# A change to a kernel

A Trainium2 kernel in Tile for eight cores. Each change is traced through the code before it is run; then its result is given, and at the end why.

## The inputs

From the reference program:

~~~python
D_MODEL = 1024
BATCH = 1
SEQ = 512
DEPTH = 2
CTX_LEN = 256
GRID_W = 64
N_HEADS = 16
N_KV_HEADS = 4
HEAD_DIM = 64
GROUP = N_HEADS // N_KV_HEADS
WINDOW = 128
BLOCK = 128
ROPE_BASE = 10000.0
ROPE_AXIS_DIM = HEAD_DIM // 2
GLA_HEADS = 4
GLA_DK = (D_MODEL // 2) // GLA_HEADS
GLA_DV = D_MODEL // GLA_HEADS
GLA_RANK = 16
GLA_NORMALIZER = 16.0
GLA_CHUNK = 64
D_FF = 4 * D_MODEL
N_MOD = 6
EPS = 1e-6
ATT_Q = N_HEADS * HEAD_DIM
ATT_KV = N_KV_HEADS * HEAD_DIM
GLA_K = GLA_HEADS * GLA_DK
GLA_V = GLA_HEADS * GLA_DV
IN_SIZES = (ATT_Q, ATT_KV, ATT_KV, GLA_K, GLA_K, GLA_V, GLA_V, 2 * GLA_RANK, D_MODEL, D_MODEL)
D_IN = ATT_Q + 2 * ATT_KV + 2 * GLA_K + 2 * GLA_V + 2 * GLA_RANK + 2 * D_MODEL
kernel_name = "hybrid_gqa_gla_prefix_dit"
NEG = -1e30
_drawn_inputs = setup_float32
def setup_float32(seed: int = 0) -> dict:
    key = jax.random.key(0)
    ks = jax.random.split(key, 20)
    nrm = lambda k, shape, s: jax.random.normal(k, shape, dtype=jnp.float32) * s
    D = D_MODEL
    return {
        "x": nrm(ks[0], (BATCH, SEQ, D), 1.0),
        "c": nrm(ks[1], (BATCH, D), 1.0),
        "ctx": nrm(ks[2], (BATCH, CTX_LEN, D), 1.0),
        "c_ctx": nrm(ks[3], (D,), 1.0),
        "w_mod": nrm(ks[4], (DEPTH, D, N_MOD * D), 0.5 * D ** -0.5),
        "b_mod": nrm(ks[5], (DEPTH, N_MOD * D), 0.02),
        "g_norm1": 1.0 + nrm(ks[6], (DEPTH, D), 0.1),
        "w_in": nrm(ks[7], (DEPTH, D, D_IN), D ** -0.5),
        "q_gain": 1.0 + nrm(ks[8], (DEPTH, HEAD_DIM), 0.1),
        "k_gain": 1.0 + nrm(ks[9], (DEPTH, HEAD_DIM), 0.1),
        "sink": nrm(ks[10], (DEPTH, N_HEADS), 0.5),
        "w_decay": nrm(ks[11], (DEPTH, 2, GLA_RANK, GLA_K), GLA_RANK ** -0.5),
        "b_decay": nrm(ks[12], (DEPTH, 2, GLA_K), 0.5),
        "gla_gain": 1.0 + nrm(ks[13], (DEPTH, GLA_DV), 0.1),
        "w_branch_attn": nrm(ks[14], (DEPTH, ATT_Q, D), ATT_Q ** -0.5),
        "w_branch_gla": nrm(ks[15], (DEPTH, GLA_V, D), GLA_V ** -0.5),
        "w_out": nrm(ks[16], (DEPTH, D, D), D ** -0.5),
        "g_norm2": 1.0 + nrm(ks[17], (DEPTH, D), 0.1),
        "w_ff1": nrm(ks[18], (DEPTH, D, D_FF), D ** -0.5),
        "w_ff2": nrm(ks[19], (DEPTH, D_FF, D), D_FF ** -0.5),
    }
def setup_float32(seed=0):
    import zlib
    import numpy as np
    out = dict(_drawn_inputs(seed))
    spreads = {}
    factors = {'q_gain': 8.0, 'k_gain': 8.0, 'sink': 8.0, 'gla_gain': 3.615}
    for name, (base, spread) in spreads.items():
        noise = np.random.default_rng([zlib.crc32(name.encode()), seed]).standard_normal(out[name].shape)
        drawn = base * np.exp(spread * noise) if base else spread * noise
        out[name] = jnp.asarray(drawn.astype(out[name].dtype))
    for name, factor in factors.items():
        out[name] = (out[name] * factor).astype(out[name].dtype)
    return out
def setup_inputs():
    return {k: jnp.asarray(v).astype(jnp.bfloat16) for k, v in setup_float32(0).items()}
~~~

## The kernel

This version passes the check below. Parts that the changes do not touch are left out, as marked.

~~~python
import heapq
import random
import ml_dtypes
import numpy as np
import concourse.bass as bass
from concourse import mybir
from concourse.kernels.custom_comms.mesh import tile_mesh_allgather_device, tile_mesh_alltoall_device
BF = mybir.dt.bfloat16
F16 = mybir.dt.float16
F32 = mybir.dt.float32
AF = mybir.ActivationFunctionType
ALU = mybir.AluOpType
AX = mybir.AxisListType
GROUPS = [list(range(8))]
EPS = 1e-6
ALL8 = ("core_a", "core_b", "hbm")
def input_shard_spec():
    return {
        "c": (None, ALL8),
        "c_ctx": (ALL8,),
        "w_mod": (None, ALL8, None),
        "gla_gain": (None, "hbm"),
        "sink": (None, ALL8),
# ... lines 24 to 31 left out
def make_consts():
    i = np.arange(128)
    same = (i[:, None] // 64) == (i[None, :] // 64)
    ident = np.eye(128, dtype=np.float32)
    tri_f = ((i[:, None] <= i[None, :]) & same).astype(np.float32)
    tri_b = ((i[:, None] >= i[None, :]) & same).astype(np.float32)
    neg = np.float32(-1e30)
    q, k = i[:, None], i[None, :]
    ms = np.concatenate([np.where(k >= q, 0, neg), np.where(k <= q, 0, neg)], 1)
    mt = np.concatenate([np.where(q >= k, 0, neg), np.where(q <= k, 0, neg)], 1)
    tok = np.arange(512)
    inv = (np.float32(10000.0) ** (-np.arange(16, dtype=np.float32) * np.float32(2.0) / np.float32(32))).astype(np.float32)
    cos = np.zeros((512, 64), np.float32)
    sin = np.zeros((512, 64), np.float32)
    for a, pos in enumerate((tok // 64, tok % 64)):
        ang = pos.astype(np.float32)[:, None] * inv[None, :]
        c, s = np.cos(ang), np.sin(ang)
        cos[:, a * 32:a * 32 + 32] = np.concatenate([c, c], 1)
        sin[:, a * 32:a * 32 + 32] = np.concatenate([-s, s], 1)
    cos = cos.reshape(4, 128, 64).transpose(1, 0, 2).reshape(128, 256)
    sin = np.tile(sin.reshape(4, 128, 1, 64), (1, 1, 3, 1)).transpose(1, 0, 2, 3).reshape(128, 768)
    c16 = np.concatenate([ident, tri_f, tri_b, cos, sin], 1).astype(np.float16)
    cb = np.concatenate([ident, tri_f, tri_b, ms, mt], 1).astype(ml_dtypes.bfloat16)
    return np.ascontiguousarray(c16), np.ascontiguousarray(cb)
class Planner:
    TRIES = 0
    SYNC = mybir.DependencyInfo(mybir.DependencyClass.Sync, mybir.DependencyReason.DATA)
    NOSYNC = mybir.DependencyInfo(mybir.DependencyClass.NoSync, mybir.DependencyReason.DATA)
    SIZE = {BF: 2, F16: 2, F32: 4, mybir.dt.int32: 4, mybir.dt.uint32: 4}
    def __init__(self, tc):
        self.tc, self.nc = tc, tc.nc
        self.slots, self.extra, self.psum = {}, [], set()
    def tile(self, t, pool, tag, bufs, psum=False):
        name = t[:].tensor.name
        self.slots.setdefault((pool, tag), (bufs, []))[1].append(name)
        if psum:
            self.psum.add(name)
        return t
    def dep(self, later, earlier):
        self.tc.add_manual_dep(later.ins, earlier.ins.name, self.SYNC, reason="plan")
        self.extra.append((later.ins.name, earlier.ins.name))
    def regions(self, args):
        out = []
        for a in args:
            ap = getattr(a, "bass_ap", None)
            if ap is None or not hasattr(a, "ap"):
                continue
            name = ap.tensor.name
            sz = self.SIZE.get(a.dtype, 4)
            pat = [tuple(x) for x in ap.ap]
            off = ap.offset if isinstance(ap.offset, int) else None
            n = 1
            for st, c in pat[1:]:
                n *= c
            if off is None or pat[0][0] <= 0:
                out.append((name, 0, 128, 0, 1 << 30, n, sz))
                continue
            row = pat[0][0]
            c0 = off % row
            ext = sum(st * (c - 1) for st, c in pat[1:]) + 1
            out.append((name, off // row, off // row + pat[0][1], c0 * sz, (c0 + ext) * sz, n, sz))
        return out
    def cost(self, i, kind, rd, wr):
        n = max([r[5] for r in wr + rd] or [1])
        if kind == "InstMatmult":
            return wr[0][5] * (2 if any(r[6] == 4 for r in rd) else 1)
        if "DMACopy" in kind:
            return 60
        if i.engine == mybir.EngineType.Activation:
            return 45 + 0.86 * n + (140 if len(rd) > 1 and n > 16 else 0)
        ps = any(r[0] in self.psum and r[6] == 4 for r in rd)
        wide = ps or any(r[6] == 4 for r in rd if r[5] > 1)
        if kind == "InstMemset":
            return 20 + n * 0.6
        if i.engine == mybir.EngineType.Pool:
            return 345 + 160 * n
        if kind == "InstReciprocal":
            return 62 + 6.4 * n
        if "is_scalar_tensor_tensor=True" in i.concise():
            return 130 + 1.04 * n
        if kind in ("InstTensorTensor", "InstTensorReduce"):
            return 65 + n * (1.05 if wide or kind == "InstTensorReduce" else 0.53)
        return 65 + n * (1.05 if ps else 0.8 if wide else 0.5)
    def run(self):
        E = mybir.EngineType
        L = []
        for i in self.nc.cur_bb.bb.instructions:
            k = type(i).__name__
            if i.engine in (E.PE, E.DVE, E.Activation, E.SP, E.Pool) and (
                    k.startswith("Inst") and k not in ("InstRegisterAlu", "InstTensorLoad")):
                L.append((i, k))
        N = len(L)
        pred = [dict() for _ in range(N)]
        index = {i.name: x for x, (i, _) in enumerate(L)}
        acc, used = {}, {}
        dur, lat, eng, net = [0.0] * N, [0.0] * N, [None] * N, [0.0] * N
        trig, table = {}, [None] * N
        tokens, waits, sem, frac = {}, [], None, [1.0] * N
        for x, (i, k) in enumerate(L):
            rd, wr = self.regions(i.ins), self.regions(i.outs)
            eng[x] = i.engine
            if k.startswith("InstRemoteDMA"):
                ready = {r[0] for r in rd} == {r[0] for r in wr}
                dur[x] = 60 if ready else 120
                if ready:
                    rd, lat[x] = [], 650
                    trig[wr[0][0]] = x
                    sem = i.concise().split("remote_sem_name=")[1].split()[0]
                    for w in (tokens.get(sem), waits[-8] if len(waits) >= 8 else None):
                        if w is not None:
                            pred[x][w] = 1
                else:
                    b = max(r[5] * r[6] for r in wr) * 128
                    net[x], lat[x] = b / 360.0, 1500
                    for r in wr:
                        if r[0] in trig:
                            pred[x][trig[r[0]]] = 1
            elif k == "InstRemoteWaitInc":
                dur[x] = 0
                tokens[sem] = x
                waits.append(x)
            elif "DMACopy" in k:
                dur[x], lat[x] = 60 if i.engine != E.Pool else 550, 1250
                r = (wr or rd)[0]
                run = 2 * 64 if not rd or not wr else 512
                b = r[5] * r[6] * (r[2] - r[1])
                net[x] = b / 330.0
            else:
                dur[x] = self.cost(i, k, rd, wr)
                if i.engine == E.PE:
                    frac[x] = min(r[2] - r[1] for r in rd) / 128
                lat[x] = {E.PE: 170, E.DVE: 130, E.Activation: 190, E.Pool: 150}[i.engine]
            if k == "InstActivation":
                f = i.concise().split("ActivationFunctionType.")[1].split()[0]
                table[x] = 1 if f == "Softplus" else 0 if f in ("Exp", "Tanh") else None
            for w, rs in ((0, rd), (1, wr)):
                for r in rs:
                    for (y, yw, p0, p1, b0, b1) in acc.get(r[0], ()):
                        if y != x and r[0] in self.psum and eng[y] == eng[x]:
                            pred[x].setdefault(y, 2 if not (w or yw) else 1)
                        elif (w or yw or r[0] in self.psum) and y != x:
                            if r[0] in self.psum or (p0 < r[2] and r[1] < p1 and b0 < r[4] and r[3] < b1):
                                pred[x][y] = 1
            for w, rs in ((0, rd), (1, wr)):
                for r in rs:
                    acc.setdefault(r[0], []).append((x, w, r[1], r[2], r[3], r[4]))
                    used.setdefault(r[0], []).append(x)
        for bufs, names in self.slots.values():
            for n in range(bufs, len(names)):
                old, new = used.get(names[n - bufs], []), used.get(names[n], [])
                for y in new:
                    for z in old:
                        if z != y:
# ... lines 185 to 191 left out
        for x in range(N):
            if eng[x] == E.SP or (eng[x] == E.Activation and "DMACopy" in L[x][1]):
                if (eng[x], "q") in last:
                    pred[x][last[eng[x], "q"]] = 2
                last[eng[x], "q"] = x
        engs = [E.PE, E.DVE, E.Activation, E.SP, E.Pool]
        ei = [engs.index(e) for e in eng]
        dma = ["DMACopy" in k for _, k in L]
        succ = [[] for _ in range(N)]
        for x in range(N):
            for y, k in pred[x].items():
                assert y < x, (L[x][0].name, L[y][0].name)
                succ[y].append((x, k))
        self.graph = (N, pred, succ, dur, lat, net, ei, table, frac, dma)
        tail = [0.0] * N
        for x in range(N - 1, -1, -1):
            m = 0 if succ[x] else net[x] + lat[x]
            for y, k in succ[x]:
                far = 0 if k == 2 else net[x] + lat[x] if net[x] or ei[x] != ei[y] else 60 * (ei[x] > 0)
                m = max(m, far + tail[y])
            tail[x] = m + dur[x] * (0.51 if ei[x] == 0 else 1)
        rng = random.Random(3)
        size = 12
        off = [0.0] * (N // size + 1)
        self.total, order = self.schedule(tail)
        for _ in range(self.TRIES):
            new = list(off)
            for g in rng.sample(range(len(off)), len(off) // 15):
                new[g] += rng.gauss(0, 1500)
            total, o = self.schedule([tail[x] + new[x // size] for x in range(N)])
            if total <= self.total:
                self.total, order, off = total, o, new
        for e in range(3):
            o = [x for x in order if ei[x] == e and L[x][1] != "InstRemoteWaitInc"]
            for a, b in zip(o, o[1:]):
                self.tc.add_manual_dep(L[b][0], L[a][0].name, self.NOSYNC, reason="plan order")
    def schedule(self, prio):
        N, pred, succ, dur, lat, net, ei, table, frac, dma = self.graph
        need = [len(p) for p in pred]
        at = [0.0] * N
        free, qfree = [0.0] * 5, [0.0] * 5
        fut, rdy = [[] for _ in range(5)], [[] for _ in range(5)]
        cur, netfree, tick, seen, streak = 0, 0.0, 0, 0, 0
        order = []
        for x in range(N):
            if not need[x]:
                heapq.heappush(fut[ei[x]], (0.0, x))
        for _ in range(N):
            t = 1e18
            for i in range(5):
                if rdy[i] or fut[i]:
                    s = free[i] if rdy[i] else max(free[i], fut[i][0][0])
                    if s < t:
                        t, e = s, i
            f, r = fut[e], rdy[e]
            while f and f[0][0] <= t + 1e-9:
                x = heapq.heappop(f)[1]
                heapq.heappush(r, (-prio[x], x))
            pick = r[0]
            if table[pick[1]] not in (None, cur):
                same = [v for v in r if table[v[1]] in (None, cur)]
                if same and min(same)[0] < pick[0] + 4000:
                    pick = min(same)
            if pick is r[0]:
                heapq.heappop(r)
            else:
                r.remove(pick)
                heapq.heapify(r)
            x = pick[1]
            d = dur[x]
            if e == 0:
                while (t + 8600) // 3413.3 > tick:
                    tick += 1
                    streak = streak + 1 if seen >= 3060 else 0
                    seen = 0
                d = max(d / (1.2, 2.4, 1.95)[min(streak, 2)] + 1, 26)
                seen += dur[x] * frac[x]
            if table[x] not in (None, cur):
                cur = table[x]
                d += 1283
            free[e] = end = t + d
            if net[x]:
                s = max(end + (1050 if dma[x] else 300), netfree, qfree[e] if dma[x] else 0)
                netfree = end = s + net[x]
                if dma[x]:
                    qfree[e] = max(end, s + 720)
            done = end + lat[x]
            order.append(x)
            for y, k in succ[x]:
                c = t + d if k == 2 else done if net[x] or ei[y] != e else t + d + (60 if e else 0)
                at[y] = max(at[y], c)
                need[y] -= 1
                if not need[y]:
                    heapq.heappush(fut[ei[y]], (at[y], y))
        return max(free), order
class Stream:
    def __init__(self, name, T, v):
        self.name, self.T, self.v = name, T, v
        self.nt, self.nch = T // 128, T // 64
        self.subs = [self]
    def sub(self, t):
        n = self.nt // len(self.subs)
        return self.subs[t // n], t % n
def kernel(tc, ins, outs):
    from contextlib import ExitStack
    with ExitStack() as es:
        build(tc, ins, outs, es)
def build(tc, ins, outs, es):
    nc = tc.nc
    PE, V, S, SP = nc.tensor, nc.vector, nc.scalar, nc.sync
# ... lines 302 to 306 left out
    pss = es.enter_context(tc.psum_pool(name="pss", bufs=3))
    ppo = es.enter_context(tc.psum_pool(name="ppo", bufs=1))
    pst = es.enter_context(tc.psum_pool(name="pst", bufs=2))
    plan = Planner(tc)
    pid_sp = nc.sync.partition_id()
    pid_v = nc.vector.partition_id()
    pid_s = nc.scalar.partition_id()
    def scoped(fn):
        def run(*a, **k):
            tag = "".join(x.name for x in a if isinstance(x, Stream))
            lay = "".join(str(x) for x in a[:1] if isinstance(x, int))
            with nc.named_scope(fn.__name__ + lay + tag):
                return fn(*a, **k)
        return run
    def T_(pool, shape, dt, name, bufs=None, tag=None):
        kw = {}
        if bufs:
            kw["bufs"] = bufs
        return plan.tile(pool.tile(shape, dt, name=name, tag=tag or name, **kw), id(pool), tag or name, bufs or 1)
    def mm_tile(shape=None, dt=F32):
        return plan.tile(psm.tile(shape or [128, 512], dt, name="mm", tag="mm"), "psm", "mm", 2, True)
    def sc_tile(shape=None, dt=F32):
        return plan.tile(pss.tile(shape or [128, 512], dt, name="sc", tag="sc"), "pss", "sc", 3, True)
    def tp_tile(shape=None, dt=F32):
        return plan.tile(pst.tile(shape or [128, 512], dt, name="tp", tag="tp"), "pst", "tp", 2, True)
    X = Stream("x", 512, 0)
    C = Stream("c", 256, 1)
    X.subs = [Stream("x0", 256, 0), Stream("x1", 256, 0)]
    SUBS = [C] + X.subs
    SH = Stream("s", 256, 0)
# ... lines 337 to 348 left out
    GP = nc.gpsimd
    S.dma_start(out=cvec[:, 0:1], in_=ins["c"].rearrange("o p -> p o"))
    S.dma_start(out=cvec[:, 1:2], in_=ins["c_ctx"].rearrange("(p o) -> p o", o=1))
    def load_rows(l, q):
        q.dma_start(out=rows[l][0:48, :], in_=ins["b_mod"][l].rearrange("(j p) -> j p", p=128))
        q.dma_start(out=rows[l][48:56, :], in_=ins["g_norm1"][l].rearrange("(j p) -> j p", p=128))
        q.dma_start(out=rows[l][56:64, :], in_=ins["g_norm2"][l].rearrange("(j p) -> j p", p=128))
    load_rows(0, GP)
    xf = {C: T_(ap_, [128, 2, 1024], BF, "xfc", tag="Ac"), X: T_(wp, [128, 4, 1024], BF, "w2")}
    SP.dma_start(out=cbf[:, 0:128], in_=nc.inline_tensor(tbf, name="ctb")[:, 0:128])
    for t in range(2):
        SP.dma_start(out=xf[C][:, t, :], in_=ins["ctx"][0, t * 128:(t + 1) * 128, :])
    loads = []
    lim = [3]
    SYNC = mybir.DependencyInfo(mybir.DependencyClass.Sync, mybir.DependencyReason.DATA)
    NOSYNC = mybir.DependencyInfo(mybir.DependencyClass.NoSync, mybir.DependencyReason.DATA)
    def wload(out, in_, after=None):
        i = SP.dma_start(out=out, in_=in_)
        if after is not None:
            plan.dep(i, after)
        if len(loads) >= lim[0]:
            plan.dep(i, loads[-lim[0]])
        loads.append(i)
    wmod, wtok, wfe, wa, wb, wo, w1, w2 = ({} for _ in range(8))
    def load_mod(l, js):
        for j in js:
            wmod[l, j] = T_(wp, [128, 1024], BF, "wmod", bufs=6)
            wload(wmod[l, j][:], ins["w_mod"][l][:, j * 1024:(j + 1) * 1024])
    def load_tok(l):
        src = ins["w_in"][l].rearrange("(k p) c -> p k c", p=128)
        wtok[l] = T_(wp, [128, 8, 416], BF, "wtok")
        kv = pid_sp // 2
        for o, n, off in ((0, 128, pid_sp * 128), (128, 64, kv * 64 + 1024), (192, 32, 4608), (224, 64, kv * 64 + 1280),
                          (288, 128, pid_sp * 128 + 2560)):
            wload(out=wtok[l][:, :, o:o + n], in_=src[:, :, bass.ds(off, n)])
    def load_feat(l, after=None):
        src = ins["w_in"][l].rearrange("(k p) c -> p k c", p=128)
        wfe[l] = T_(wp, [128, 5, 8, 128], BF, "wfe")
        kv = pid_sp // 2
        offs = (kv * 128 + 1536, kv * 128 + 2048, pid_sp * 128 + 3584, pid_sp * 128 + 4640, pid_sp * 128 + 5664)
        for j in (1, 0, 2, 3, 4):
            for k in ((0, 8),) if l == 0 else ((0, 4), (4, 8)):
                wload(out=wfe[l][:, j, k[0]:k[1]], in_=src[:, k[0]:k[1], bass.ds(offs[j], 128)], after=after)
    def load_rest(l):
        for d, nm, key in ((wa, "wa", "w_branch_attn"), (wb, "wb", "w_branch_gla"), (wo, "wo", "w_out")):
            d[l] = T_(wp, [128, 8, 128], BF, nm)
            src = ins[key][l].rearrange("(k p) c -> p k c", p=128)
            for k in (0, 4):
                wload(out=d[l][:, k:k + 4], in_=src[:, k:k + 4])
        w1[l] = T_(wp, [128, 8, 512], BF, "w1")
        src = ins["w_ff1"][l].rearrange("(k p) c -> p k c", p=128)
        for k in range(0, 8, 2):
            wload(out=w1[l][:, k:k + 2], in_=src[:, k:k + 2])
        w2[l] = T_(wp, [128, 4, 1024], BF, "w2")
        src = ins["w_ff2"][l].rearrange("(k p) c -> p k c", p=128)
        for k in range(4):
            wload(out=w2[l][:, k:k + 1], in_=src[:, k:k + 1])
# ... lines 406 to 423 left out
    def after(i, anchor):
        return i
    def late_rows():
        load_rows(1, SP)
        SP.dma_start(out=gg[:], in_=ins["gla_gain"].rearrange("l p -> p l"))
        V.tensor_scalar(out=gainh[:], in0=gg[:], scalar1=0.5, scalar2=None, op0=ALU.mult)
        vec_cols(1)
    def layer_consts(l, anchor):
        class Q:
            def __init__(self, e):
                self.e = e
            def __getattr__(self, k):
                return lambda *a, **kw: after(getattr(self.e, k)(*a, **kw), anchor)
        CQ, V = Q(GP if l == 0 else SP), Q(nc.vector)
# ... lines 438 to 472 left out
    def vec_cols(l):
        pv = tp_tile([128, 64], BF)
        PE.transpose(pv[:], rows[l][:], idb[0:64, 0:64])
        V.tensor_copy(out=cols[l][:], in_=pv[:])
# ... lines 477 to 486 left out
    def compute_mod(l, js):
        with nc.named_scope(f"mod{l}"):
            n = len(js)
            pm = tp_tile([128, n, 8, 2])
            for a, j in enumerate(js):
                for e in range(8):
                    PE.matmul(pm[:, a, e, :], wmod[l, j][:, e * 128:(e + 1) * 128], sc[:], start=True, stop=True)
            snd = T_(cst, [128, n * 16], F32, f"ms{l}{js[0]}", tag="ms")
            V.tensor_copy(out=snd[:], in_=pm[:].rearrange("p a e v -> p (a e v)"))
            rcv = T_(tp_, [128, 8, n * 16], F32, "mr") if l or js[0] else T_(ap_, [128, 8, n * 16], F32, "mr0", tag="Yx1")
            allgather(rcv[:], snd[:], SH)
            return rcv
    def mod_sum(l, js, rcv):
        with nc.named_scope(f"mod{l}"):
            n, j0 = len(js), js[0]
            al = allm[l][:, j0:j0 + n].rearrange("p j e v -> p (j e) v")
            tot = T_(cst, [128, n * 8, 2], F32, f"mt{l}{j0}", tag="mt")
            V.tensor_reduce(out=tot[:].rearrange("p a v -> p (a v)"), in_=rcv[:].rearrange("p r f -> p f r"), axis=AX.X, op=ALU.add)
            V.tensor_tensor(out=al, in0=tot[:], in1=cols[l][:, j0 * 8:(j0 + n) * 8].unsqueeze(2).to_broadcast([128, n * 8, 2]), op=ALU.add)
            for j in js:
                if j in (1, 4):
                    g = cols[l][:, 48 + 8 * (j // 3):56 + 8 * (j // 3)].unsqueeze(2).to_broadcast([128, 8, 2])
                    V.scalar_tensor_tensor(out=allm[l][:, j], in0=allm[l][:, j], scalar=1.0, in1=g, op0=ALU.add, op1=ALU.mult)
                elif j == 2:
                    V.tensor_scalar(out=allm[l][:, j], in0=allm[l][:, j], scalar1=0.5, scalar2=None, op0=ALU.mult)
            if l == 1 or j0 > 0:
                V.tensor_copy(out=own[l][:, j0:j0 + n].unsqueeze(2), in_=allm[l][:, j0:j0 + n, bass.ds(pid_v, 1), :])
    def M(l, s, j):
        return own[l][:, j, s.v:s.v + 1]
    xT = {}
    def residual():
        for s in SUBS:
            big, t0 = (C, 0) if s is C else (X, 2 * X.subs.index(s))
            p = tp_tile([128, s.T], BF)
            for t in range(2):
                PE.transpose(p[:, t * 128:(t + 1) * 128], xs[big][:, t0 + t, :], idb)
            xT[s] = T_(ap_, [128, s.T], F32, "xT" + s.name, bufs=2)
            V.tensor_copy(out=xT[s][:], in_=p[:])
    def exchange(out, in_, stream, **pat):
        wait_ns = 1500 if out.shape[-1] * out.shape[1] < 512 else 3000
        with tc.collective(replica_groups=GROUPS, shared_outs=[out], sems=1, stream=stream) as cc:
            inc = cc.remote_dma_broadcast_einops(out, in_, remote_sem=cc.sems[0], **pat)
            cc.wait_inc(cc.sems[0], inc, acquire=[out], expected_ns=wait_ns)
    def allgather(out, in_, s):
        exchange(out, in_, s.name, repeat="R p f -> S p R f")
    def alltoall(out, in_, s):
        exchange(out, in_, s.name, rearrange="R p S f -> S p R f")
    def rows_bcast(rstd, s):
        pb = tp_tile([128, s.T])
        for t in range(s.nt):
            PE.matmul(pb[:, t * 128:(t + 1) * 128], rstd[:, t:t + 1].to_broadcast([128, 128]), idf[:], start=True, stop=True)
        return pb
    def tok_stats(s, sq, name):
        pq = tp_tile([128, s.nt])
        for t in range(s.nt):
            PE.matmul(pq[:, t:t + 1], sq[:, t * 128:(t + 1) * 128], ones[:, 0:1], start=True, stop=True)
        ssm = T_(tp_, [128, s.nt], F32, "ssm" + s.name, bufs=2)
        V.tensor_copy(out=ssm[:], in_=pq[:])
        sse = T_(tp_, [128, 8, s.nt], F32, "sse" + s.name, bufs=2)
        allgather(sse[:], ssm[:], s)
        return sse
    def norm_sq(s, x):
        sq = T_(tp_, [128, s.T], BF, "sq" + s.name)
        S.activation(out=sq[:], in_=x[:], func=AF.Square, scale=1.0 / 32)
        return sq
# ... lines 552 to 661 left out
    def att_out(l, s, QT, mk, us):
        mxs, kls = mk
        res = {}
        for u in us:
# ... lines 666 to 668 left out
            V.tensor_tensor(out=mx[:, 0], in0=mx[:, 0], in1=skb, op=ALU.max)
            if s is X:
                V.tensor_tensor(out=mx[:, 0], in0=mx[:, 0], in1=mx[:, 1], op=ALU.max)
            V.tensor_scalar(out=nm[:], in0=mx[:, 0], scalar1=-1.0, scalar2=None, op0=ALU.mult)
            V.tensor_tensor(out=mx[:, 2], in0=nm[:], in1=skb, op=ALU.add)
# ... lines 674 to 680 left out
            po = plan.tile(ppo.tile([128, 4, 128], F32, name="po", tag="po"), "ppo", "po", 1, True)
            for bb in range(2):
                b = s.subs.index(u) * 2 + bb
                kts = kls[b]
                PT = T_(tp_, [128, 6, 256], BF, "PT", bufs=2)
                for i in range(0, len(kts), 2):
                    grp = kts[i:i + 2]
                    p = sc_tile([128, 2, 256])
                    for g, (ks, t) in enumerate(grp):
                        m = None
                        if ks is X and t == b - 1:
                            m = mT[0]
                        if ks is X and t == b + 1:
                            m = mT[1]
                        PE.matmul(p[:, g, :], KT[ks][:, t * 128:(t + 1) * 128], QT[:, b].rearrange("p h q -> p (h q)"), start=True, stop=(m is None))
                        if m is not None:
                            PE.matmul(p[:, g, :].rearrange("p (h q) -> p h q", h=2), idb, m.unsqueeze(1).to_broadcast([128, 2, 128]), start=False, stop=True)
                    S.activation(out=PT[:, i:i + len(grp), :], in_=p[:, 0:len(grp), :], func=AF.Exp, scale=0.125)
                for hh in range(2):
                    for i, (ks, t) in enumerate(kts):
                        PE.matmul(po[:, 2 * bb + hh, 0:65], PT[:, i, hh * 128:(hh + 1) * 128], VG[ks][:, t, 63:128], start=(i == 0), stop=(i == len(kts) - 1))
            rc = T_(tp_, [128, 4], F32, "rc", bufs=2)
            V.tensor_tensor(out=rc[:].unsqueeze(2), in0=po[:, :, 0:1], in1=esk[:].rearrange("p b h -> p (b h)").unsqueeze(2), op=ALU.add)
            V.reciprocal(rc[:], rc[:])
            on = T_(tp_, [128, 4, 64], BF, "on", bufs=2)
            V.tensor_tensor(out=on[:], in0=po[:, :, 1:65], in1=rc[:].unsqueeze(2).to_broadcast([128, 4, 64]), op=ALU.mult)
            pt = tp_tile([128, 256], BF)
            for bb in range(2):
                PE.transpose(pt[:, bb * 128:(bb + 1) * 128], on[:, 2 * bb:2 * bb + 2, :].rearrange("p h d -> p (h d)"), idb)
            At = T_(tp_, [128, u.T], BF, "At" + u.name)
            V.tensor_copy(out=At[:], in_=pt[:])
            res[u] = T_(ap_, [128, 8, u.T], BF, "A" + u.name)
            allgather(res[u][:], At[:], u)
        return res
    lnst = {}
    def tanh(out, in_):
        i = S.activation(out=out, in_=in_, func=AF.Tanh, scale=0.5)
    @scoped
    def gla_z(l, s, g16, t0):
        pz = sc_tile([128, 2, 256])
        for t in range(2):
            PE.matmul(pz[:, t, :], KT[s][:, (t0 + t) * 128:(t0 + t + 1) * 128], wd[l][:], start=True, stop=True)
        lnst["last"] = S.activation(out=g16[:, t0:t0 + 2, :], in_=pz[:], func=AF.Softplus, scale=-1.0)
    @scoped
    def gla_prep(l, s, h, full, g16):
# ... lines 726 to 734 left out
        for d in range(2):
            pb = sc_tile([128, s.T])
            for t in range(s.nt):
                PE.matmul(pb[:, t * 128:(t + 1) * 128], g16[:, t, d * 128:(d + 1) * 128], tri16[d], start=True, stop=True)
            dl = T_(tp_, [128, s.nch], F32, f"dl{d}" + s.name)
            S.activation(out=dl[:].unsqueeze(2), in_=pb[:].rearrange("p (c k) -> p c k", k=64)[:, :, (63 if d == 0 else 0):(64 if d == 0 else 1)], func=AF.Exp, scale=-1.0 / 16)
            em = T_(tp_, [128, s.T], BF, "em" + s.name)
            S.activation(out=em[:], in_=pb[:], func=AF.Exp, scale=1.0 / 16)
            if full:
                ep = T_(tp_, [128, s.T], BF, "ep" + s.name)
                S.activation(out=ep[:], in_=pb[:], func=AF.Exp, scale=-1.0 / 16)
                qin = T_(tp_, [128, s.T], BF, f"qin{d}" + s.name)
                V.tensor_tensor(out=qin[:], in0=gq[:], in1=ep[:], op=ALU.mult)
                r["qin"][d] = qin
            kin = T_(tp_, [128, s.T], BF, f"kin{d}" + s.name)
            V.tensor_tensor(out=kin[:], in0=gk[:], in1=em[:], op=ALU.mult)
            pt = tp_tile([128, s.T], BF)
            for t in range(s.nt):
                PE.transpose(pt[:, t * 128:(t + 1) * 128], kin[:, t * 128:(t + 1) * 128], idb)
            kt = T_(tp_, [128, s.T], BF, f"kt{d}" + s.name)
            V.tensor_copy(out=kt[:], in_=pt[:])
            r["kin"][d], r["ktok"][d], r["dl"][d] = kin, kt, dl
        return r
    class GState:
        pass
    @scoped
    def gla_states(l, s, r, gs):
        for d in range(2):
            order = list(range(s.nch)) if d == 0 else list(range(s.nch - 1, -1, -1))
            pks = [(sc_tile if d == 0 else mm_tile)([128, s.nt, 128]) for _ in range(2)]
            for hf in range(2):
                for t in range(s.nt):
                    PE.matmul(pks[hf][:, t, :], r["ktok"][d][hf * 64:hf * 64 + 64, t * 128:(t + 1) * 128],
                              VG[s][hf * 64:hf * 64 + 64, t, 128:256], start=True, stop=True)
            for n, c in enumerate(order):
                kv = pks[c % 2][:, c // 2, :]
                U = T_(tp_, [128, 128], F32, f"U{d}", bufs=4)
                if gs.U[d] is None:
                    V.tensor_copy(out=U[:], in_=kv)
                else:
                    V.scalar_tensor_tensor(out=U[:], in0=gs.U[d][:], scalar=gs.dl[d], in1=kv, op0=ALU.mult, op1=ALU.add)
                gs.Sb[(s, d, c)] = gs.cur[d]
                dlc = r["dl"][d][:, c:c + 1]
                if not (s is X and n == s.nch - 1):
                    Sb = T_(tp_, [128, 128], BF, f"Sb{d}_{s.name}{c}")
                    S.activation(out=Sb[:], in_=U[:], func=AF.Copy, scale=dlc)
                    gs.cur[d] = Sb
                gs.U[d], gs.dl[d] = U, dlc
    @scoped
    def gla_out(l, s, h, r, gs):
        aT = [None, None]
        for d in range(2):
            pa = sc_tile([128, s.nt, 128])
            for t in range(s.nt):
                sl = slice(t * 128, (t + 1) * 128)
                PE.matmul(pa[:, t, :], r["kin"][d][:, sl], r["qin"][d][:, sl], start=True, stop=True)
            aT[d] = T_(tp_, [128, s.nt, 128], BF, f"aT{d}" + s.name)
            V.tensor_tensor(out=aT[d][:], in0=pa[:], in1=trib[d].unsqueeze(1).to_broadcast([128, s.nt, 128]), op=ALU.mult)
        pg = proj_feat(l, s, h, 2, "gr")
        tg = T_(tp_, [128, s.T], BF, "tg" + s.name, tag="ep" + s.name)
        tanh(tg[:], pg[:])
        sil = T_(tp_, [128, s.T], BF, "sil" + s.name)
        V.scalar_tensor_tensor(out=sil[:], in0=tg[:], scalar=1.0, in1=pg[:], op0=ALU.add, op1=ALU.mult)
        po = tp_tile([128, s.T])
        for t in range(s.nt):
            sl = slice(t * 128, (t + 1) * 128)
            ops = []
            for d in range(2):
                ops.append((po[:, sl], VG[s][:, t, 128:256], aT[d][:, t, :]))
            for d in range(2):
                for hf in range(2):
                    c = 2 * t + hf
                    Sb = gs.Sb[(s, d, c)]
                    if Sb is not None:
                        cs = slice(c * 64, (c + 1) * 64)
                        ops.append((po[:, cs], Sb[:], r["qin"][d][:, cs]))
            for i, (o, a, bb) in enumerate(ops):
                PE.matmul(o, a, bb, start=(i == 0), stop=(i == len(ops) - 1), skip_group_check=True)
        sq = T_(tp_, [128, s.T], BF, "gsq" + s.name, tag="em" + s.name)
        S.activation(out=sq[:], in_=po[:], func=AF.Square, scale=1.0 / 16)
        og = T_(tp_, [128, s.T], F32, "og" + s.name, tag="og" + s.name)
        V.scalar_tensor_tensor(out=og[:], in0=po[:], scalar=gainh[:, l:l + 1], in1=sil[:], op0=ALU.mult, op1=ALU.mult)
        return og, tok_stats(s, sq, "g")
    @scoped
    def gla_send(l, s, st):
        og, sse = st
        tot = T_(tp_, [128, s.nt], F32, "tot" + s.name, bufs=2)
        pr = (pid_v // 2) * 2
        V.tensor_tensor(out=tot[:].unsqueeze(1), in0=sse[:, bass.ds(pr, 1), :], in1=sse[:, bass.ds(pr + 1, 1), :], op=ALU.add)
# ... lines 824 to 826 left out
        for i, u in enumerate(s.subs):
            G = T_(tp_, [128, u.T], BF, "G" + u.name, tag="hm" + u.name)
# ... lines 829 to 834 left out
    def gates(l, s, h):
        ts = []
        for j in (3, 4):
            p = proj_feat(l, s, h, j, "gg")
            t = T_(tp_, [128, s.T], BF, f"gt{j}" + s.name)
            tanh(t[:], p[:])
            ts.append(t)
        return ts
    @scoped
    def branch(l, s, A, G, gt):
        y = T_(tp_, [128, s.T], BF, "y" + s.name)
        p = mm_tile([128, 2, s.T])
        for i, (w, a) in enumerate(((wa[l], A), (wb[l], G))):
            for k in range(8):
# ... lines 849 to 853 left out
        Y = T_(ap_, [128, 8, s.T], BF, "Y" + s.name)
# ... lines 855 to 857 left out
    def out_proj(l, s, Y):
        p = mm_tile([128, s.T])
        for k in range(8):
            PE.matmul(p[:], wo[l][:, k, :], Y[:, k, :], start=(k == 0), stop=(k == 7))
        x1 = T_(ap_, [128, s.T], F32, "xT" + s.name, bufs=2)
        V.scalar_tensor_tensor(out=x1[:], in0=p[:], scalar=M(l, s, 2), in1=xT[s][:], op0=ALU.mult, op1=ALU.add)
        xT[s] = x1
        return send_norm(s, x1, M(l, s, 4))
    def send_norm(s, x, A):
        with nc.named_scope("sendn" + s.name):
            snd = T_(tp_, [128, s.T + 2 * s.nt], BF, "sn" + s.name, tag="hm" + s.name)
            sq = norm_sq(s, x)
            V.tensor_scalar(out=snd[:, 0:s.T], in0=x[:], scalar1=A, scalar2=None, op0=ALU.mult)
            pq = tp_tile([128, s.nt])
            for t in range(s.nt):
                PE.matmul(pq[:, t:t + 1], sq[:, t * 128:(t + 1) * 128], ones[:, 0:1], start=True, stop=True)
            V.tensor_copy(out=snd[:, s.T:].bitcast(F32), in_=pq[:])
            xg = T_(ap_, [128, 8, s.T + 2 * s.nt], BF, "hh" + s.name, tag="h" + s.name)
            allgather(xg[:].bitcast(F32), snd[:].bitcast(F32), s)
            return xg
    @scoped
    def in_bias():
        sa = T_(cst, [128, 8, 2], BF, "sha")
        V.tensor_copy(out=sa[:], in_=allm[1][:, 0])
        for n, tile in ((4, btok), (5, bfe)):
            p = tp_tile([128, n, 2])
            for j in range(n):
                m = min(128, 416 - 128 * j) if n == 4 else 128
                for k in range(8):
                    w = wtok[1][:, k, j * 128:j * 128 + m] if n == 4 else wfe[1][:, j, k, :]
                    PE.matmul(p[0:m, j, :], w, sa[:, k, :], start=(k == 0), stop=(k == 7))
            c = T_(cst, [128, 5, 2], BF, "bcol")
            if n == 4:
                V.memset(c[:, 3, :], 0.0)
                V.tensor_copy(out=c[:, 0:3], in_=p[:, 0:3])
                V.tensor_copy(out=c[0:32, 3], in_=p[0:32, 3])
            else:
                V.tensor_copy(out=c[:], in_=p[:])
            pt = mm_tile([2, n, 128], BF)
            for j in range(n):
                PE.transpose(pt[:, j, :], c[:, j, :], idb)
            V.tensor_copy(out=tile[:], in_=pt[:])
    def late_norm(s, i, u):
        tot = T_(tp_, [128, 2], F32, "tot" + u.name, bufs=2)
        V.tensor_reduce(out=tot[:], in_=h[u][:, :, 256:].bitcast(F32).rearrange("p r t -> p t r"), axis=AX.X, op=ALU.add)
        inv = T_(tp_, [128, 2, 2], BF, "inv" + u.name)
        V.memset(inv[:], 0.0)
        ms = T_(tp_, [128, 2], F32, "msq" + u.name)
        V.tensor_scalar(out=ms[:], in0=tot[:], scalar1=EPS, scalar2=None, op0=ALU.add)
        rsqrt(tot)
        V.tensor_tensor(out=inv[:, :, s.v], in0=ms[:], in1=tot[:], op=ALU.mult)
        p = tp_tile([2, 256], BF)
        for t in range(2):
            PE.transpose(p[:, t * 128:(t + 1) * 128], inv[:, t, :], idb)
        V.tensor_copy(out=rms[s][:, i * 256:(i + 1) * 256], in_=p[:])
        S.activation(out=rbx[s][:, i * 256:(i + 1) * 256], in_=rows_bcast(tot, u)[:], func=AF.Copy)
        return tot
    shift2 = {}
    def ff_bias(l):
        with nc.named_scope(f"ffb{l}"):
            sa = T_(cst, [128, 8, 2], BF, "sha")
            V.tensor_copy(out=sa[:], in_=allm[l][:, 3])
            p = tp_tile([128, 4, 2])
            for f in range(4):
                for k in range(8):
                    PE.matmul(p[:, f, :], w1[l][:, k, f * 128:(f + 1) * 128], sa[:, k, :], start=(k == 0), stop=(k == 7))
            shift2[l] = T_(cst, [128, 4, 2], F32, f"shift2_{l}")
            V.tensor_copy(out=shift2[l][:], in_=p[:])
    @scoped
    def ff(l, s, h2):
        fT = T_(tp_, [128, 4, s.T], BF, "fT" + s.name, tag="fT" + str(int(s is X.subs[0])))
        tot = T_(tp_, [128, s.nt], F32, "tot" + s.name, bufs=2)
        V.tensor_reduce(out=tot[:], in_=h2[:, :, s.T:].bitcast(F32).rearrange("p r t -> p t r"), axis=AX.X, op=ALU.add)
        rsqrt(tot)
        rb = T_(tp_, [128, s.T], F32, "rb" + s.name, tag="xa" + s.name)
        for f in range(0, 4, 2):
            p = mm_tile([128, 2, s.T])
            for g in range(2):
                for k in range(8):
# ... lines 937 to 940 left out
            for g in range(2):
                V.tensor_tensor(out=rl[:, g, :], in0=p[:, g, :], in1=rb[:], op=ALU.mult)
                V.tensor_scalar(out=rl[:, g, :], in0=rl[:, g, :], scalar1=shift2[l][:, f + g, s.v:s.v + 1], scalar2=0.0, op0=ALU.add, op1=ALU.max)
                S.activation(out=fT[:, f + g, :], in_=rl[:, g, :], func=AF.Square)
        out = []
        n = 128 if l == 1 and s is X.subs[1] else 256
        for i, a in enumerate(range(0, s.T, n)):
            snd = T_(ap_, [128, 8, n], BF, "A" + s.name, tag=("A", "Ga")[i] + s.name)
            w = 512 // n
            for r in range(0, 8, w):
                p = sc_tile([128, w, n])
                for g in range(w):
                    for k in range(4):
# ... lines 954 to 963 left out
    def ff_sum(l, s, rcvs):
        x2 = T_(ap_, [128, s.T], F32, "xT" + s.name, bufs=2)
        for a, n, rcv in rcvs:
            p = mm_tile([128, n])
            for r in range(8):
                PE.matmul(p[:], idb, rcv[:, r, :], start=(r == 0), stop=(r == 7))
            V.scalar_tensor_tensor(out=x2[:, a:a + n], in0=p[:], scalar=M(l, s, 5), in1=xT[s][:, a:a + n], op0=ALU.mult, op1=ALU.add)
        xT[s] = x2
    @scoped
    def finish(s, i):
        oo = outs[0][0].rearrange("(t p) c -> t p c", p=128)
        for t in range(s.nt):
            xo = T_(tp_, [128, 128], BF, "xo", bufs=2)
            V.tensor_copy(out=xo[:], in_=xT[s][:, t * 128:(t + 1) * 128])
            p = tp_tile([128, 128], BF)
            PE.transpose(p[:], xo[:], idb)
            ot = T_(tp_, [128, 128], BF, "ot" + str(t) + s.name, tag=("sq", "hm")[t] + s.name)
            V.tensor_copy(out=ot[:], in_=p[:])
            oall = T_(ap_, [128, 8, 128], BF, "oa" + str(t) + s.name, tag=("h" + s.name, "hc" if s is X.subs[0] else "Gac")[t])
            allgather(oall[:], ot[:], s)
            (SP if t % 2 == 0 else S).dma_start(out=oo[i * s.nt + t], in_=oall[:].rearrange("p r c -> p (r c)"))
    h = {}
    def stream_h(s):
        with nc.named_scope("start" + s.name):
            big, t0 = (C, 0) if s is C else (X, 2 * X.subs.index(s))
            ss = T_(tp_, [128, 2], F32, "ss0" + s.name)
            for t in range(2):
# ... lines 991 to 1002 left out
            for q in range(2):
                p = sc_tile([128, 4, 256], BF)
                for t in range(2):
                    for k in range(4):
# ... lines 1007 to 1009 left out
    def stream_mod(s, ps):
        with nc.named_scope("start" + s.name):
            for k in range(8):
                A, B = (allm[0][:, j, k, s.v:s.v + 1] for j in (1, 0))
                o, i = h[s][:, k, :], ps[k // 4][:, k % 4, :]
                if k < 4:
                    V.tensor_scalar(out=o, in0=i, scalar1=A, scalar2=B, op0=ALU.mult, op1=ALU.add)
                else:
                    S.activation(out=o, in_=i, func=AF.Identity, scale=A, bias=B)
# ... lines 1019 to 1031 left out
    def post_steps(l, s, A, G, gt):
        Y = branch(l, s, A, G, gt)
        yield
        xg = out_proj(l, s, Y)
        yield
        rcv = ff(l, s, xg)
        yield
        ff_sum(l, s, rcv)
        if l == 1:
            finish(s, X.subs.index(s))
            return
        h[s] = send_norm(s, xT[s], M(1, s, 1))
    def split(g):
        return {u: [t[:, i * 256:(i + 1) * 256] for t in g] for i, u in enumerate(X.subs)}
    def newstate():
        gs = GState()
        gs.U, gs.dl, gs.cur, gs.Sb = [None, None], [None, None], [None, None], {}
        return gs
    g16, gp, A, G, gt, st = {}, {}, {}, {}, {}, {}
    QT = QTt
    x0, x1 = X.subs
    def inproj(l, s, u, full):
        t0 = 2 * s.subs.index(u)
        qkv(l, s, h, full, u, t0)
        if t0 == 0:
            g16[s] = T_(tp_, [128, s.nt, 256], F16, "g16" + s.name)
        gla_z(l, s, g16[s], t0)
    gs = newstate()
# ... lines 1060 to 1062 left out
    gp[C] = gla_prep(0, C, h, True, g16[C])
# ... lines 1064 to 1066 left out
    gp[X] = gla_prep(0, X, h, True, g16[X])
# ... lines 1068 to 1073 left out
    gla_states(0, X, gp[X], gs)
    G.update(gla_send(0, C, stC))
    pc = post_steps(0, C, A[C], G[C], gt[C])
    A.update(att_out(0, X, QT[X], mkX, [x0]))
    next(pc, None)
    stX = gla_out(0, X, h, gp[X], gs)
    ff_bias(0)
    A.update(att_out(0, X, QT[X], mkX, [x1]))
    next(pc, None)
    G.update(gla_send(0, X, stX))
    gt.update(split(gates(0, X, h)))
    lim[0] = 2
    load_mod(1, range(6))
    load_tok(1)
    load_feat(1)
    next(pc, None)
    rcv = compute_mod(1, range(6))
    p0 = post_steps(0, x0, A[x0], G[x0], gt[x0])
    p1 = post_steps(0, x1, A[x1], G[x1], gt[x1])
    next(p0, None)
    mod_sum(1, range(6), rcv)
    in_bias()
    next(p1, None)
    next(pc, None)
    next(p0, None)
    next(pc, None)
    layer_consts(1, None)
    next(p1, None)
    gs = newstate()
    next(p0, None)
    next(p1, None)
    load_rest(1)
    next(p0, None)
    inproj(1, C, C, False)
    next(p1, None)
    next(p0, None)
    gp[C] = gla_prep(1, C, h, False, g16[C])
    gla_states(1, C, gp[C], gs)
    next(p1, None)
    inproj(1, X, x0, True)
    inproj(1, X, x1, True)
    gp[X] = gla_prep(1, X, h, True, g16[X])
    mkX = attention(1, X, QT[X])
    gla_states(1, X, gp[X], gs)
    A.update(att_out(1, X, QT[X], mkX, [x0]))
    stX = gla_out(1, X, h, gp[X], gs)
    A.update(att_out(1, X, QT[X], mkX, [x1]))
    gt.update(split(gates(1, X, h)))
    G.update(gla_send(1, X, stX))
    ff_bias(1)
    p0 = post_steps(1, x0, A[x0], G[x0], gt[x0])
    p1 = post_steps(1, x1, A[x1], G[x1], gt[x1])
    for _ in range(4):
        next(p0, None)
        next(p1, None)
    plan.run()
    print("PLAN", plan.total)
~~~

## The check

Each version is built for the chip and then run in the instruction-level simulator with its race detector on. The run must end, and the outputs must be finite and agree with the reference within bounds. A version can fail by a data race, a semaphore race, a deadlock, NaN or inf, wrong values, a read of memory that it has not written, or a refusal by the build. The simulator fills memory that was never written with NaN and refuses most reads of bytes that still belong to an earlier tile. Tile gives a tile its slot at its first write; tiles of one tag take their slots in the order in which the code first writes them, while other ready work may be reordered; a deadlock over slots is found when the kernel is built.

## Change 1, to the kernel above

~~~diff
--- before.py
+++ after.py
@@ -153,9 +153,9 @@
             elif "DMACopy" in k:
                 dur[x], lat[x] = 60 if i.engine != E.Pool else 550, 1250
                 r = (wr or rd)[0]
-                run = 2 * 64 if not rd or not wr else 512
                 b = r[5] * r[6] * (r[2] - r[1])
-                net[x] = b / 330.0
+                run = min([list(a.bass_ap.ap)[-1][1] * 2 for a in list(i.ins) + list(i.outs) if getattr(a, "bass_ap", None) is not None] or [512])
+                net[x] = b / (330.0 if run >= 512 else 178.0)
             else:
                 dur[x] = self.cost(i, k, rd, wr)
                 if i.engine == E.PE:
@@ -271,8 +271,11 @@
                 d += 1283
             free[e] = end = t + d
             if net[x]:
-                s = max(end + (1050 if dma[x] else 300), netfree, qfree[e] if dma[x] else 0)
-                netfree = end = s + net[x]
+                s = max(end + (1050 if dma[x] else 300), qfree[e] if dma[x] else 0)
+                if net[x] > 200:
+                    s = max(s, netfree)
+                    netfree = s + net[x]
+                end = s + net[x]
                 if dma[x]:
                     qfree[e] = max(end, s + 720)
             done = end + lat[x]
@@ -761,7 +764,11 @@
     def gla_states(l, s, r, gs):
         for d in range(2):
             order = list(range(s.nch)) if d == 0 else list(range(s.nch - 1, -1, -1))
-            pks = [(sc_tile if d == 0 else mm_tile)([128, s.nt, 128]) for _ in range(2)]
+            if s is C:
+                both = sc_tile([128, 2, 2, 128]) if d == 0 else plan.tile(ppo.tile([128, 2, 2, 128], F32, name="po", tag="po"), "ppo", "po", 1, True)
+                pks = [both[:, hf] for hf in range(2)]
+            else:
+                pks = [(sc_tile if d == 0 else mm_tile)([128, s.nt, 128]) for _ in range(2)]
             for hf in range(2):
                 for t in range(s.nt):
                     PE.matmul(pks[hf][:, t, :], r["ktok"][d][hf * 64:hf * 64 + 64, t * 128:(t + 1) * 128],
@@ -893,7 +900,7 @@
                 V.tensor_copy(out=c[0:32, 3], in_=p[0:32, 3])
             else:
                 V.tensor_copy(out=c[:], in_=p[:])
-            pt = mm_tile([2, n, 128], BF)
+            pt = sc_tile([2, n, 128], BF)
             for j in range(n):
                 PE.transpose(pt[:, j, :], c[:, j, :], idb)
             V.tensor_copy(out=tile[:], in_=pt[:])
@@ -1092,7 +1099,6 @@
     p1 = post_steps(0, x1, A[x1], G[x1], gt[x1])
     next(p0, None)
     mod_sum(1, range(6), rcv)
-    in_bias()
     next(p1, None)
     next(pc, None)
     next(p0, None)
@@ -1104,6 +1110,7 @@
     next(p1, None)
     load_rest(1)
     next(p0, None)
+    in_bias()
     inproj(1, C, C, False)
     next(p1, None)
     next(p0, None)
~~~

### Trace

1. The diff by hunk.
 - Planner `run`: the unused `run = 2 * 64 ...` goes; a new `run` takes the smallest innermost count times 2 over a DMA's operands, and `net[x]` divides by 330 or 178.
 - Planner `schedule`: `netfree` now binds only transfers with `net[x] > 200`.
 - `gla_states`: for `s is C`, one tile `both` of shape [128, 2, 2, 128] F32 replaces two tiles; d=0 takes pool pss tag "sc" (3 slots), d=1 takes ppo tag "po" (1 slot). `pks[hf]` becomes the view `both[:, hf]`.
 - `in_bias`: `pt` moves from tag "mm" to tag "sc".
 - Main: `in_bias()` moves from after `mod_sum(1, ...)` to just before `inproj(1, C, C, False)`.

2. Planner cost hunk. The expression reads `a.bass_ap.ap`, the list that `regions` already unpacks as `[tuple(x) for x in ap.ap]`, so entry `[-1][1]` is a count. For `rows[l][0:48, :]` it is 128, giving 256 bytes and the 178 rate; for a `w_mod` load it is 1024, giving 2048 and 330. An operand without `bass_ap` is filtered, and an empty list becomes `[512]`. The result is a float in `net[x]`, which nothing emitted reads. Only priorities and times change.

3. Planner schedule hunk. With `net[x] = 100`, `s` skips `netfree` and `end = s + 100`; with 800, `netfree` advances. `end` is set on both paths before `done = end + lat[x]`. Could a different order close a cycle? A node enters `fut` only when `need[y]` reaches 0, so `order` is a topological order of `pred`, and the NoSync chain for PE, DVE and ACT follows it. The slot rule over `self.slots` still adds its edges (part of that loop is left out). The registered edges keep later tiles of a tag behind older ones, so the new estimates alone give no cycle.

4. Space and indexing of `both`. Per partition it holds 2 × 2 × 128 × 4 = 2048 bytes, exactly one PSUM bank, the same as the [128, 4, 128] F32 tile of `att_out` under tag "po". C has T=256, so nt=2 and nch=4. `pks[hf][:, t, :]` covers bytes 0-511 (hf 0, t 0), 512-1023 (hf 0, t 1), 1024-1535 (hf 1, t 0), 1536-2047 (hf 1, t 1). Reads: c=0 takes hf 0 t 0, c=1 takes hf 1 t 0, c=2 hf 0 t 1, c=3 hf 1 t 1. Every region read is written first, for d=0 (0,1,2,3) and d=1 (3,2,1,0) alike. Shapes and indices agree.

5. Do the four `start=True` matmuls harm each other's sums? Each `start` clears written-bits over the whole bank on the quadrants, but no data. Every group is a single matmul with `stop=True`, so nothing later has to accumulate, and 128 output partitions fill whole quadrants. Values stay right under sequential execution.

6. Which rows of the array does each matmul use? The operands are `r["ktok"][d][hf * 64:hf * 64 + 64, ...]` and `VG[s][hf * 64:hf * 64 + 64, t, 128:256]`. For hf=0 they start at partition 0 with K=64, row tile (0, 0). For hf=1 they start at partition 64 with K=64, row tile (64, 0). The output of both is partitions 0-127 of `both`. So two different row tiles write one bank on all four quadrants.
 Before the change hf=0 and hf=1 had separate tiles, and two live tiles never share a bank; that separation is what the hunk removes.

7. Does anything order those writes? In program order for d=0: (hf 0, t 0), (hf 0, t 1), (hf 1, t 0), (hf 1, t 1). The second and third use different row groups. The Trainium skill's page on PSUM says that different row tiles may not access one bank at the same time, that software must synchronise them, and that two such writes of one tiling mode into one bank × quadrant raise the collision error, with no arbitration in hardware. The TensorE page has matmuls on distinct row groups running concurrently, starting about 4 ns apart, even though starts and ends follow program order. Queue order therefore does not keep them apart.
 What could add a wait? Tile gives two TensorE instructions in one tile queue order only. In Planner, the branch `if r[0] in self.psum and eng[y] == eng[x]` sets a `pred` entry for scheduling, not a semaphore. The final `add_manual_dep(..., self.NOSYNC, reason="plan order")` fixes issue order alone. `plan.dep`, which is Sync, is called here by `wload` and not by `gla_states`. No printed line separates the row tiles.

8. Could data dependencies separate them by chance? Both hf halves read the same `ktok` tile, written by one `V.tensor_copy(out=kt[:], in_=pt[:])`, and the same `VG[C]`. Once the hf=0 matmuls may start, the hf=1 inputs from that copy are ready too. The plan may put another matmul between them, but nothing requires it. The pattern occurs at d=0 and d=1, in layer 1 by the printed `gla_states(1, C, gp[C], gs)`; the layer 0 call for C lies on left-out lines. Each has its own hf 0 to hf 1 boundary, and each is an unordered pair. This is a PSUM bank conflict.

9. Tag "po" with one slot. In layer 1 `gla_states` for C is written before `att_out(1, ...)`, and its d=1 reads into `U` need nothing from a later "po" tile, so the slot is released. The d=0 "sc" tile lives until four DVE reads end, with two further slots. No cycle shows there.

10. `in_bias`. `pt` of [2, 5, 128] BF is 1280 bytes, within a bank; it is filled by transposes and drained by one copy. Its new position follows `load_tok(1)`, `load_feat(1)` and `mod_sum(1, ...)`, so `wtok[1]`, `wfe[1]` and `allm[1]` are written. `btok` and `bfe` are written before `inproj(1, C, C, False)`; the moved-over printed steps of `post_steps` do not name them. Tag "sha" goes `ff_bias(0)`, `in_bias`, `ff_bias(1)` as before. `layer_consts` is partly left out and cannot be judged. The transposes and copies use full row starts at partition 0, so step 6's problem does not recur.

11. Weighing. The planner hunks, the bank size, the "po" slot and the `in_bias` move show no fault. The merged bank in `gla_states` puts row tiles 0 and 64 into the same bank and quadrants with queue order alone, and that is the first fault expected. Values would stay finite if the writes were serialised, so the forecast is a data race in the form of a PSUM bank conflict.

Verdict before the run: it fails with a data race (chance of passing: 8 in 100).

### Result

The version failed with a data race.

~~~text
concourse.bass_interp.WorkerRaceCondition: Worker process crashed during simulation: 1 (exit code 1), 2 (exit code 1), 3 (exit code 1), 4 (exit code 1), 5 (exit code 1), 7 (exit code 1), 8 (exit code 1)
Worker 1 raised bass_rust.PsumBankConflict: PSUM bank conflict (core 0): PE WRITE(po_667) and the earlier PE WRITE(po_667) both use PSUM bank 5, partitions 0-31, and nothing orders them: the earlier instruction is PE instruction #384 and engine PE is only synchronized with PE instructions through #366. PSUM collision: two Tensor Engine matmuls from different row tiles (stationary operands at SBUF partitions 0 and 64, tiling mode 64x128) write the same PSUM bank quadrant (partitions 0-127 and 0-127) without ordering. The PE array runs different row tiles of one tiling mode concurrently; on trn2 [cut]
Prior Instruction I-669 :  PE Matmult out=[dt.float32@po_667_set+128:[[512, 128], [1, 128]]] in=[dt.bfloat16@VGc_191_set+384:[[512, 64], [1, 128]], dt.bfloat16@kt1c_633_set+128:[[256, 64], [1, 128]]] start_tensor_calc=True stop_tensor_calc=True tile_size=(64, 128) tile_position=(0, 0) ldweights=False  layer=timed_kernel/gla_states0c
Current Instruction I-670 :  PE Matmult out=[dt.float32@po_667_set+256:[[512, 128], [1, 128]]] in=[dt.bfloat16@VGc_191_set+32896:[[512, 64], [1, 128]], dt.bfloat16@kt1c_633_set+16384:[[256, 64], [1, 128]]] start_tensor_calc=True stop_tensor_calc=True tile_size=(64, 128) tile_position=(64, 0) ldweights=False  layer=timed_kernel/gla_states0c
Prior Instruction Traceback:
File "kernel.py", line 301, in kernel
build(tc, ins, outs, es)
File "kernel.py", line 1072, in build
gla_states(0, C, gp[C], gs)
File "kernel.py", line 322, in run
return fn(*a, **k)
File "kernel.py", line 774, in gla_states
~~~

## Trying a fix

Steps 6 and 7 found it: I-669 (hf 0, t 1, po_667+128, row tile 0) and I-670 (hf 1, t 0, +256, row tile 64) write bank 5 unordered; the message is cut. `both` must hold one row tile, so banks should be divided by hf, not d.

~~~diff
--- before.py
+++ after.py
@@ -763,9 +763,10 @@
     @scoped
     def gla_states(l, s, r, gs):
+        if s is C:
+            both = [sc_tile([128, 2, 2, 128]), plan.tile(ppo.tile([128, 2, 2, 128], F32, name="po", tag="po"), "ppo", "po", 1, True)]
         for d in range(2):
             order = list(range(s.nch)) if d == 0 else list(range(s.nch - 1, -1, -1))
             if s is C:
-                both = sc_tile([128, 2, 2, 128]) if d == 0 else plan.tile(ppo.tile([128, 2, 2, 128], F32, name="po", tag="po"), "ppo", "po", 1, True)
-                pks = [both[:, hf] for hf in range(2)]
+                pks = [b[:, d] for b in both]
             else:
                 pks = [(sc_tile if d == 0 else mm_tile)([128, s.nt, 128]) for _ in range(2)]
~~~

Each bank now receives one row tile: 0 in the "sc" tile, 64 in the "po" tile. Both stay at 2048 bytes, still one slot of each tag. The d=1 matmuls now share banks with the d=0 reads, which Tile orders; their `start=True` keeps data. Both slots are held over both directions, but nothing inside asks for another "sc" or "po" tile. A fault elsewhere in the change, such as the moved `in_bias`, could still be hidden; that risk looks small. Chance of passing: 88 in 100.

The patched version passed the check.

The run confirms that dividing the banks by hf removes the unordered pair in both directions, and nothing that it hid shows; it was not run on a chip. The patch cures the fault and keeps one "sc" and one "po" tile. It gives up an overlap: the d=1 matmuls wait for the d=0 reads of the same banks. The planner hunks and the moved `in_bias` passed only together with it, so none is proven alone.

## Why change 1 failed

The rule, from the Trainium skill's PSUM page, is that TensorE writes from different row tiles of one tiling mode may not meet unordered in one bank × quadrant. Separate tiles for the two halves protected these lines before the change.

A chip could be harmed too: the PSUM page records error 1004 for such writes at 4 or more fp32 columns, and these write 128. This kernel on a chip: not run.

The trace in hindsight. Steps 6 and 7 decided it, and they hold. The result confirms the hf 0 to hf 1 boundary that step 7 singled out. It was reported at d=1 of layer 0, whose call step 8 left to omitted lines; the traceback shows that call exists.

Steps 4 and 10 recount: 2 × 2 × 128 × 4 = 2048 bytes, and `pt` is 5 × 128 × 2 = 1280 bytes.

The patched version keeps the planner hunks and the moved `in_bias` and passed, which supports steps 3, 9 and 10 without testing any of them alone. The left-out lines of `layer_consts` stay unseen.

To carry over. When PSUM tiles are merged to save banks, check the start partitions of the matmul operands: matmuls with K=64 at partitions 0 and 64, for example, are different row tiles. If they write the same bank × quadrant in one tiling mode, they need separate banks, or a wait or an explicit drain between them, since TensorE queue order does not keep them apart.
